# A change to a kernel

A Trainium2 kernel in raw Bass. Each change is traced through the code before it is run; then its result is given, and at the end why.

## The inputs

From the reference program:

~~~python
D_MODEL = 1024
BATCH = 1
SEQ = 512
DEPTH = 1
D_MIX = D_MODEL
ATT_WIDTH = D_MIX // 2
POOL_WIDTH = D_MIX - ATT_WIDTH
HEAD_DIM = 64
N_HEADS = ATT_WIDTH // HEAD_DIM
IDX_HEADS = 4
IDX_DIM = 64
IDX_ROPE_DIM = 32
INDEX_TOPK = 256
POOL_WINDOWS = (2, 4, 8, 16)
N_POOL_GROUPS = len(POOL_WINDOWS)
POOL_CH = POOL_WIDTH // N_POOL_GROUPS
D_FF = 2816
ROPE_THETA = 10000.0
NORM_EPS = 1e-6
Q_BLOCK = 128
IN_SPLITS = (ATT_WIDTH, ATT_WIDTH, ATT_WIDTH, IDX_HEADS * IDX_DIM, IDX_DIM, IDX_HEADS, POOL_WIDTH)
IN_COLS = sum(IN_SPLITS)
GRID_W = 64
CTX_LEN = 256
A_HEADS = 8
A_KV_HEADS = 2
A_GROUPS = A_HEADS // A_KV_HEADS
B_HEADS = 8
B_KV_HEADS = 2
B_GROUPS = B_HEADS // B_KV_HEADS
WINDOW = 128
BLOCK = 128
CONV_WIDTH = 3
LN_EPS = 1e-5
QK_EPS = 1e-6
N_MOD = 6
DEEPNORM_ALPHA = (2.0 * DEPTH) ** 0.25
DEEPNORM_BETA = (8.0 * DEPTH) ** -0.25
OFF_QA = 0
OFF_KA = OFF_QA + A_HEADS * HEAD_DIM
OFF_VA = OFF_KA + A_KV_HEADS * HEAD_DIM
OFF_QB = OFF_VA + A_KV_HEADS * HEAD_DIM
def setup_inputs(seed=0):
    out = dict(first_inputs(seed))
    for name, value in second_inputs(seed + 1).items():
        if name != "x":
            out[name + "_2"] = value
    return out
def setup_inputs(seed=0):
    import zlib
    import numpy as np
    out = dict(_drawn_inputs(seed))
    spreads = {}
    factors = {'ffn1_norm': 4.541,
     'mix_norm': 3.858,
     'q_norm': 8.0,
     'k_norm': 8.0,
     'ffn2_norm': 7.579,
     'ctx_2': 8.0,
     'c_ctx_2': 4.854,
     'b_mod_2': 6.121,
     'b_in_2': 8.0,
     'attn_sink_2': 8.0,
     'q_norm_g_2': 8.0,
     'k_norm_g_2': 8.0,
     'w_branch_a_2': 2.715,
     'w_branch_b_2': 3.194,
     'ln1_b_2': 2.873,
     'conv_b_2': 8.0,
     'ln2_b_2': 2.851}
    for name, (base, spread) in spreads.items():
        noise = np.random.default_rng([zlib.crc32(name.encode()), seed]).standard_normal(out[name].shape)
        drawn = base * np.exp(spread * noise) if base else spread * noise
        out[name] = jnp.asarray(drawn.astype(out[name].dtype))
    for name, factor in factors.items():
        out[name] = (out[name] * factor).astype(out[name].dtype)
    return out
~~~

## The kernel

This version passes the check below. Parts that the changes do not touch are left out, as marked.

~~~python
from contextlib import ExitStack
import numpy as np
import concourse.bass as bass
from concourse import mybir
F32 = mybir.dt.float32
F32R = mybir.dt.float32r
I32 = mybir.dt.int32
ALU = mybir.AluOpType
ACT = mybir.ActivationFunctionType
AX_X = mybir.AxisListType.X
P = 128
D = 1024
S = 512
# ... lines 14 to 20 left out
DH = 64
NH = 8
ATT = NH * DH
NKV = 2
# ... lines 25 to 40 left out
SLAB = 8 * P
# ... lines 42 to 62 left out
    before = np.where(col >= row, np.float32(0), neg)
    after = np.where(col <= row, np.float32(0), neg)
# ... lines 65 to 111 left out
def _build(nc, t, stack):
# ... lines 113 to 121 left out
    def ffn(name, gate, up, up_off, down):
        for n, (f0, nf) in enumerate(PARTS_OF[name]):
            stage(f"{name}_up{n}", 2 * nf, SLAB, lambda i, j, f0=f0: [
# ... lines 125 to 128 left out
    def columns(name, w, first, n):
        stage(name, n, SLAB, lambda i, j: [(0, kview(w)[:, :, bass.ds((i * 4 + j) * P + first, P)])])
# ... lines 131 to 135 left out
    stage("ctxkv", 4, SLAB, lambda i, j: [(0, kview(w_in2)[:, 4 * (j % 2):4 * (j % 2) + 4,
# ... lines 137 to 151 left out
    stage("merge", KT, SLAB, lambda i, j: [
# ... lines 153 to 170 left out
    def at(name, where, cols, dt=F32):
        room, first = where
        base, size = first_byte[room]
        assert (first + cols) * 4 <= size, (name, room)
        return nc.alloc_sbuf_tensor_at(name, [P, cols], dt, offset=base + first * 4)
# ... lines 176 to 180 left out
    region("stats", 3 * S)
    actH = at("actH", ("act", 0), KT * S, F32R)
    actL = at("actL", ("act", KT * S), KT * S, F32R)
    hidH = at("hidH", ("hid", 0), KT * S, F32R)
    hidL = at("hidL", ("hid", KT * S), KT * S, F32R)
    region("raw", SLOTS * SLAB)
    raw = at("raw", ("raw", 0), SLOTS * SLAB)
    region("high", SLOTS * SLAB)
    wH = at("wH", ("high", 0), SLOTS * SLAB, F32R)
    region("low", SLOTS * SLAB)
    wL = at("wL", ("low", 0), SLOTS * SLAB, F32R)
    region("const", N_CONST)
    const = at("const", ("const", 0), N_CONST)
    cols = sb("cols", 4 * P)
    ones = sb("ones", P)
    gain0 = sb("gain0", KT)
    zero = sb("zero", 1)
    rB = at("rB", ("stats", 0), S)
    acc = at("acc", ("stats", S), S)
    sq = at("sq", ("stats", 2 * S), S)
    rn = sb("rn", ST)
    small = sb("small", 4 * 64)
    modc = sb("modc", 48)
    modx = sb("modx", 16)
    silu_c = sb("silu_c", 16)
    gain1 = sb("gain1", 2 * DH)
    gain2 = sb("gain2", 2 * DH)
    region("rope", 4 * ST * DH + 512)
    ropeT = at("ropeT", ("rope", 0), 4 * ST * DH)
    biasx = at("biasx", ("rope", 4 * ST * DH), 512)
    sink = sb("sink", 2 * NH)
    kHA = at("kHA", ("kv", 0), NKV * (CTX + S), F32R)
    kHB = at("kHB", ("kv", 1536), NKV * (CTX + S), F32R)
    kLA = at("kLA", ("free", 8320 - NKV * (CTX + S)), NKV * (CTX + S), F32R)
    kLB = at("kLB", ("rope", 0), NKV * (CTX + S), F32R)
    vA = at("vA", ("kv", 3072), (CT + ST) * NKV * DH)
    vB = at("vB", ("kv", 3840), (CT + ST) * NKV * DH)
    pool_head = sb("pool_head", 16)
    inv_w = sb("inv_w", len(POOL_WINDOWS))
    k_scale = sb("k_scale", ST * NH)
    ssq = sb("ssq", 64)
    stat = sb("stat", 4 * 32)
    ln_col = sb("ln_col", 2 * KT)
    ln_mean = sb("ln_mean", 4 * ST)
    ln_out = sb("ln_out", 2 * KT)
    exp_of_zero = sb("exp_of_zero", 1)
    def cv(name):
        a, w = CONST[name]
        return const[:, a:a + w]
    ident = cv("ident")
    def col(name, n):
        g, first, _ = VEC[name]
        return cols[:, bass.ds(n + (g * P + first), 1)]
    g1 = at("g1", ("free", 0), S)
    sg = at("sg", ("free", S), S)
    ur = at("ur", ("free", 2 * S), S)
    h = at("h", ("free", 3 * S), S)
    xnat = at("xnat", ("hid", 0), ST * D)
    vec_rows = at("vec_rows", ("hid", ST * D), 4 * P)
    mod_raw = at("mod_raw", ("free", 4 * S), 4096)
    mod_acc = at("mod_acc", ("free", 4 * S + 4096), 1024)
    hcH = [at("hcH0", ("kv", 4 * S), 4 * CTX, F32R), at("hcH1", ("free", 12 * S + 9 * P), 4 * CTX, F32R)]
    hcL = [at("hcL0", ("hid", 6 * S), 4 * CTX, F32R), at("hcL1", ("hid", 14 * S), 4 * CTX, F32R)]
    ctx_nat = at("ctx_nat", ("kv", 0), CT * D)
    tA = at("tA", ("free", 0), S)
    tB = at("tB", ("free", S), S)
    u_pool = at("u_pool", ("free", 2 * S), 4 * S)
    work = at("work", ("free", 6 * S), 9 * P)
    v1 = at("v1", ("free", 6 * S + 9 * P), ST * ATT)
    pool_w = at("pool_w", ("free", 10 * S + 9 * P), 4 * P)
    kctx = at("kctx", ("kv", 0), 4 * P)
    rel = at("rel", ("free", 12 * S + 9 * P), 2 * S)
    qiT = at("qiT", ("hid", 0), 4 * S)
    kiT = at("kiT", ("hid", 4 * S), S)
    rel_room = [at(f"rel_i{n}", ("hid", n * S), S) for n in (5, 6, 7, 11, 12, 13, 14, 15)]
    pi = at("pi", ("hid", KT * S), ST * IDX_COLS)
    q1 = at("q1", ("hid", 0), ST * ATT)
    k1 = at("k1", ("hid", KT * S), ST * ATT)
    qT1 = at("qT1", ("kv", 4 * P), NH * P)
    kT1 = at("kT1", ("act", 0), 4 * S)
# ... lines 261 to 267 stand in the diff
    total2A = [at(f"total2A{n}", ("free", (ST + n) * S), S) for n in range(4)]
    total2B = [at(f"total2B{n}", ("kv", (n + 1) * S), S) for n in range(2)]
    total2B += [at(f"total2B{n + 2}", ("const", CONST["causal"][0] + n * S), S) for n in range(2)]
    shifted_q = [at(f"shifted_q{n}", ("stats", n * S), S, F32R) for n in range(3)]
    shifted_q += [at("shifted_q3", ("free", ST * 1536), S, F32R)]
    qB0 = at("qB0", ("raw", 3 * SLAB), NH * P, F32R)
    qA1 = at("qA1", ("raw", 2 * SLAB), NH * P, F32R)
    qB1 = at("qB1", ("raw", 0), NH * P, F32R)
    identR = at("identR", ("const", CONST["causal"][0]), P, F32R)
    maskR = at("maskR", ("const", CONST["sin2"][0]), 2 * P, F32R)
    neg_max = sb("neg_max", 20, F32R)
    unit = sb("unit", DH)
    nat = at("nat", ("free", 0), ST * 1536)
    bias2 = at("bias2", ("free", ST * 1536), 1536)
    tC = at("tC", ("free", ST * 1536 + 1536), 640)
    gates = at("gates", ("hid", 0), 16 * S)
    qA = at("qA", ("act", 0), NH * S, F32R)
    qB = at("qB", ("act", NH * S), NH * S, F32R)
    qA0 = at("qA0", ("const", CONST["cos1"][0]), NH * P, F32R)
    attnT = at("attnT", ("free", 0), 8 * S)
    attnL = at("attnL", ("free", 0), 8 * S, F32R)
    mA = at("mA", ("free", 2 * ST * ATT), S)
    mB = at("mB", ("free", 2 * ST * ATT + S), S)
    cg = at("cg", ("free", 0), 2 * S)
    cu = at("cu", ("free", 2 * S), 2 * S)
    h3 = at("h3", ("free", 6 * S), S)
    sq2 = at("sq2", ("free", 4 * S), 2 * S)
    dev = at("dev", ("free", 10 * S), 2 * S)
    early = at("early", ("free", 7 * S), S)
    ln2_gB = at("ln2_gB", ("kv", 0), D)
    ln2_bB = at("ln2_bB", ("kv", D), D)
    out_nat = at("out_nat", ("free", 8 * S), ST * D)
    aff = at("aff", ("free", 8 * S), 2 * HS)
    ps = stack.enter_context(nc.psum_tensor("ps", [P, 8, 512], F32))
    def sem(name):
        return stack.enter_context(nc.semaphore(name))
    x_in = [sem(f"x_in{n}") for n in range(2 * ST)]
    first_in = sem("first_in")
    vec_in, const_in, misc_in, ctx_in, bias_in = sem("vec_in"), sem("const_in"), sem("misc_in"), sem("ctx_in"), sem("bias_in")
    tables_in = sem("tables_in")
    late_gate = sem("late_gate")
    table_ready = sem("table_ready")
    v_late, v_block = sem("v_late"), sem("v_block")
    raw_in = [sem(f"raw_in{j}") for j in range(SLOTS)]
    mod_in = [sem(f"mod_in{q}") for q in range(2)]
    cleared = sem("cleared")
    hi_ready = sem("hi_ready")
    lo_ready = sem("lo_ready")
    slab_done = sem("slab_done")
    drained_v, drained_a = sem("drained_v"), sem("drained_a")
    v_step, a_step, p_step = sem("v_step"), sem("a_step"), sem("p_step")
    vec_T, cols_ready = sem("vec_T"), sem("cols_ready")
    gain_in, gain_T, gain_ready = sem("gain_in"), sem("gain_T"), sem("gain_ready")
    xT = sem("xT")
    act_hi = sem("act_hi")
    act_ready = sem("act_ready")
    hid_ready = sem("hid_ready")
    sq_ready = sem("sq_ready")
    acc_done = sem("acc_done")
    row_sum, rn_ready, row_bcast = sem("row_sum"), sem("rn_ready"), sem("row_bcast")
    stat_out = sem("stat_out")
    silu_ready = sem("silu_ready")
    h_ready, h_high = sem("h_ready"), sem("h_high")
    silu_c_ready = sem("silu_c_ready")
    mod_half, mod_sum, mod_cols = sem("mod_half"), sem("mod_sum"), sem("mod_cols")
    ctx_T, ctx_drained, hc_ready = sem("ctx_T"), sem("ctx_drained"), sem("hc_ready")
    kctx_ready = sem("kctx_ready")
    idx_rot, idx_T, idx_cols, idx_keys, idx_qk, idx_rel, idx_rel_used = (sem(n) for n in (
        "idx_rot", "idx_T", "idx_cols", "idx_keys", "idx_qk", "idx_rel", "idx_rel_used"))
    qi_zero = sem("qi_zero")
    scored = sem("scored")
    pooled, pool_mm, pool_hi, pool_lo = sem("pooled"), sem("pool_mm"), sem("pool_hi"), sem("pool_lo")
    k_scaled, k_rot = sem("k_scaled"), sem("k_rot")
    q_scaled, q_rot = sem("q_scaled"), sem("q_rot")
    exp_begun = sem("exp_begun")
    qk_sq, qk_rot, qk_T, qk_out = sem("qk_sq"), sem("qk_rot"), sem("qk_T"), sem("qk_out")
    att_qk, q2_rot, q2_T, q2_hi, q2_lo, k2_hi = (sem(n) for n in ("att_qk", "q2_rot", "q2_T", "q2_hi", "q2_lo", "k2_hi"))
    logit, probs, prob_T, probT_a, probT_v, pv, attn_out = (sem(n) for n in (
        "logit", "probs", "prob_T", "probT_a", "probT_v", "pv", "attn_out"))
    lg_done, lg_max, shift_ready, shift_T, shift_row = (sem(n) for n in (
        "lg_done", "lg_max", "shift_ready", "shift_T", "shift_row"))
    q_copied, sink_diag, tables2 = sem("q_copied"), sem("sink_diag"), sem("tables2")
    turned_qk, prob_ready, step_pv, added_p, added_v = (sem(n) for n in (
        "turned_qk", "prob_ready", "step_pv", "added_p", "added_v"))
# ... lines 352 to 381 left out
    def wide(T):
        return T >= ST
    def key_blocks(T):
        near = [b for b in range(T + 1, T + 4) if CT <= b < CT + ST]
        return list(range(CT + ST)) if wide(T) else near + list(range(CT))
    def mask_block(T, s):
        b = key_blocks(T)[s]
        return None if wide(T) or b not in (T + 1, T + 3) or b < CT else (T + 1, T + 3).index(b)
    STEPS2 = [(T, s) for T in range(TILES2) for s in range(len(key_blocks(T)))]
    STEP_OF = {ts: i for i, ts in enumerate(STEPS2)}
# ... lines 392 to 394 left out
    def room_of(n):
        T, head = divmod(n, NH)
        context, band = head // 4 * (CTX + S), cv("band")
        near, odd = context + CTX + (T - 1) * P, n % 2
        if wide(T):
# ... lines 400 to 409 left out
    def four(T):
        return slice(0, 5) if wide(T) else slice(DH, DH + 5)
# ... lines 412 to 480 left out
    flat = ps[:].rearrange("p b n -> p (b n)")
    def prob2(T, s, kv):
        ring, first = (prob2B, STEP_OF[ST, 0]) if wide(T) else (prob2A, 0)
        return ring[(STEP_OF[T, s] - first) % 4 * 2 + kv]
    def total2(T, kv):
        return (total2B if wide(T) else total2A)[T % 2 * 2 + kv]
# ... lines 487 to 489 left out
    def queries(T, kv):
        if T in QUERY_HOME:
            return four_heads(QUERY_HOME[T][:, kv * S:(kv + 1) * S])
        q = (qB if wide(T) else qA)[:].rearrange("p (m s) -> p m s", m=NH)
# ... lines 494 to 497 left out
    def added_to(T, s, kv):
        adds = [(t, e, v) for t, e in STEPS2 for v in range(NKV) if added_by_pool(t, e)]
        return adds.index((T, s, kv)) + 1
    def added_by_pool(T, s):
        return 0 < s < last_step(T) if wide(T) else True
# ... lines 503 to 508 left out
    def turned(n, branch):
# ... lines 510 to 515 left out
        high, low = ((b[:].rearrange("p (v s) -> p v s", v=NKV)) for b in ((kHA, kHB)[branch], (kLA, kLB)[branch]))
        if what == "c":
            return src, high[own, :, 0:CTX], low[own, :, 0:CTX], high[other, :, 0:CTX]
        src = ps[own, TURN_BANK[n], :]
        return src, high[own, h, CTX:], low[own, h, CTX:], high[other, h, CTX:]
# ... lines 521 to 532 left out
        for to, frm in ((0, half), (half, 0)):
# ... lines 534 to 558 left out
    def _(sp):
# ... lines 560 to 567 left out
        def slab(st, i, j, first=False):
            if not first:
                sp.wait_ge(lo_ready, (i * 4 + (st["base"] + j - 3)) * 2)
            if st["name"] == "merge" and isinstance(i, int) and i == 0 and j >= 2:
                sp.wait_ge(total_done, ST)
                if j == 3:
                    sp.wait_ge(turned_qk, 2 * STEP_OF[ST, last_step(ST)] + 2)
            if st["name"] == "merge" and i == 1 and j == 0:
                sp.wait_ge(turned_qk, 2 * STEP_OF[ST + 1, last_step(ST + 1)] + 2)
            for c, src, *rows in st["sources"](i, j):
                k, n = src.shape[1], src.shape[2]
                dst = raw[rows[0] if rows else slice(0, P), j * SLAB + c * P:j * SLAB + c * P + k * n].rearrange(
# ... lines 580 to 621 left out
    def _(pool):
# ... lines 623 to 629 left out
        def lows(st, i, then=None, slots=range(SLOTS), halves=(0, 1)):
            for j in slots:
                a, w = j * SLAB, st["width"]
# ... lines 633 to 685 left out
        def add_probs(T, e, kv):
            if not added_by_pool(T, e):
                return
            total, first = total2(T, kv), 1 if wide(T) else 0
            pool.wait_ge(prob_ready, 2 * STEP_OF[T, e] + kv + 1)
            if e > first:
                pool.wait_ge(added_p, added_to(T, e - 1, kv))
            elif not wide(T):
# ... lines 694 to 696 left out
            before = prob2(T, 0, kv) if wide(T) and e == first else total
            G.tensor_tensor(total[:], before[:], prob2(T, e, kv)[:], ALU.add).then_inc(added_p, 1)
# ... lines 699 to 702 left out
        for st in stages:
# ... lines 704 to 722 left out
            else:
# ... lines 724 to 735 left out
                if st["name"] == "merge":
# ... lines 737 to 741 left out
                    for kv in range(NKV):
                        sink_added(0, kv)
                    for T, e in STEPS2:
# ... lines 745 to 748 left out
                        for kv in range(NKV):
# ... lines 750 to 778 left out
    def _(pe):
# ... lines 780 to 795 left out
        def feature_tiles(name, opH, opL, ready, K=KT, drained=drained_v, after=None, late=None, peel=0, during=None, tail=None,
                          first=None, paired=False):
            st = stage_of[name]
            def body(i, js=range(SLOTS)):
                for j in js:
                    pe.wait_ge(drained, i * 4 + (drain_base[name] + j - 3))
                    for k in range(K):
# ... lines 803 to 806 left out
                        a = j * SLAB + k * P
# ... lines 808 to 831 left out
        def slab_pair(name, ready, K, after=None):
            st, d0 = stage_of[name], drain_base[name]
            for ks in (range(K - 1), (K - 1,)):
                for j in range(2):
                    for k in ks:
# ... lines 837 to 841 left out
                        a = j * SLAB + k * P
# ... lines 843 to 848 left out
        def token_tiles(name, width, bank0, before, after=None, tiles=None, inside=None, bank_free=None):
            st = stage_of[name]
            before()
            for j in range(SLOTS):
                for kk in range(2):
                    k, a = 2 * j + kk, j * SLAB + kk * width
# ... lines 855 to 901 left out
        def first_slabs():
# ... lines 903 to 919 left out
            for j in range(1, SLOTS):
                pe.wait_ge(drained_v, 4 + [X_BANK[m] for m in X_LAST].index(j) + 1)
                for k in range(KT):
                    if k in (0, KT // 2):
                        pe.wait_ge(lo_ready, j * 2 + (1 if k == 0 else 2))
                    a = j * SLAB + k * P
# ... lines 926 to 940 left out
        def token_halves(name, ready, K, seen, early, hook):
            st, d0 = stage_of[name], drain_base[name]
            slab_pair(name, ready, K)
            for j in range(2, SLOTS):
                pe.wait_ge(lo_ready, (st["base"] + j + 1) * 2)
                pe.wait_ge(drained_v, d0 + j - 3)
                for k in range(K):
                    a = j * SLAB + k * P
# ... lines 949 to 952 left out
            for half in range(2):
                for j in range(SLOTS):
# ... lines 955 to 959 left out
                    for k in range(K):
                        a = j * SLAB + k * P
# ... lines 962 to 989 left out
        def third_slabs():
            st, d0 = stage_of["f3_up0"], drain_base["f3_up0"]
            for half in range(2):
                for js in ((0, 1, 2), (3,)):
                    for k in range(KT):
                        for j in js:
# ... lines 996 to 1002 left out
                            a = j * SLAB + k * P
# ... lines 1004 to 1070 left out
        for j in range(SLOTS):
            pe.wait_ge(lo_ready, (st["base"] + j + 1) * 2)
            for kk in range(4):
                if (j, kk) == (2, 2):
                    row_sums(1)
                k, a = 4 * (j % 2) + kk, j * SLAB + kk * 256
# ... lines 1077 to 1112 left out
        for j in range(SLOTS):
            pe.wait_ge(lo_ready, (st["base"] + j + 1) * 2)
            pe.wait_ge(drained_v, drain_base["ctxkv"] + j + 1)
            for k in range(KT):
                a = j * SLAB + k * P
# ... lines 1118 to 1226 left out
        def logits2(n):
# ... lines 1228 to 1243 left out
            for key, w in pieces:
                out = flat[:, at_col:at_col + w]
                if wide(T):
# ... lines 1247 to 1252 left out
        def shift_rows(T, kv):
# ... lines 1254 to 1262 left out
            nc.tensor.transpose(flat[0:5, shift_col(T, kv):][:, 0:P], maxima_of(T, kv).bitcast(F32), ident).then_inc(shift_T, 1)
        def turned_logits(T, e, kv):
            i, a = STEP_OF[T, e], kv * (CTX + S) + key_blocks(T)[e] * P
            kH, kL, rows = (kHB, kLB, slice(0, P)) if wide(T) else (kHA, kLA, slice(0, DH + 5))
# ... lines 1267 to 1270 left out
            else:
                pe.wait_ge(prob_ready, 2 * i - 1 + kv)
# ... lines 1273 to 1282 left out
            mm.then_inc(turned_qk, 1)
        def step_values(T, e):
            v, b = (vB if wide(T) else vA), key_blocks(T)[e]
            pe.wait_ge(prob_ready, 2 * STEP_OF[T, e] + 2)
# ... lines 1287 to 1290 left out
            for kv, half in enumerate((lower, upper)):
                mm = product(ps[half, 7, :], v[:, b * NKV * DH + kv * DH:][:, 0:DH], prob2(T, e, kv)[:],
                             e == 0, e == last_step(T))
            mm.then_inc(step_pv, 1)
        def totals_spread(T):
            if wide(T):
                pe.wait_ge(added_v, 2 * (T - ST) + 2)
            else:
                pe.wait_ge(added_p, added_to(T, last_step(T), 1))
# ... lines 1300 to 1306 left out
        def second_attention():
            for T, e in STEPS2:
# ... lines 1309 to 1333 left out
                if (T, e) == STEPS2[-1]:
# ... lines 1335 to 1337 left out
        def out1_part(j, ks):
            for k in ks:
                if j == 0 and k < 4:
                    pe.wait_ge(hid_ready, NF + 4 + k + 1)
                a = j * SLAB + k * P
# ... lines 1343 to 1369 left out
        def turn2(n):
# ... lines 1371 to 1382 left out
            else:
                src = [kctx[:, (m % 2 * NKV + m // 2) * P:] for m in range(4)]
# ... lines 1385 to 1399 left out
        def merge_part(j, ks):
            pe.wait_ge(lo_ready, (merge_base + j + 1) * 2)
            for k in ks:
                if j == 0:
                    pe.wait_ge(attn_low, len(HIGHS) if k >= 4 else highs_to("tile", 3))
                a = j * SLAB + k * P
# ... lines 1406 to 1413 left out
        for before in LAST_VALUES[last_step(TILES2 - 1) + 1]:
# ... lines 1415 to 1419 left out
        for j in range(SLOTS):
            pe.wait_ge(lo_ready, (merge_base + 4 + j + 1) * 2)
            pe.wait_ge(drained_v, drain_base["merge"] + j + 1)
            for k in range(KT):
                a = j * SLAB + k * P
# ... lines 1425 to 1454 left out
    def _(act):
# ... lines 1456 to 1467 left out
        def split(st, i, j):
            if st is None:
                return
            a, w = j * SLAB, st["width"]
# ... lines 1472 to 1502 left out
        for k in range(KT):
            act.wait_ge(xT, k + 1)
            nc.scalar.activation(tile(actH, k), bank(X_BANK[k]), ACT.Copy, scale=gain0[:, k:k + 1]).then_inc(act_hi, 1)
# ... lines 1506 to 1544 left out
        def normed(name, gain, acc0):
            def drain(i, j):
                m = i * 4 + j
                act.wait_ge(drained_v, i * 4 + (drain_base[name] + j + 1))
                nc.scalar.activation(tile(actH, m), tile(x, m), ACT.Copy, scale=col(gain, m)).then_inc(act_hi, 1)
# ... lines 1550 to 1566 left out
        def token_stage(name, bank0, into, width, wait=None, first=None, order=range(ST)):
# ... lines 1568 to 1577 left out
            for q in order:
                if name == "v":
                    act.wait_ge(v_block, q + 1)
                nc.scalar.activation(into[:, q * width:(q + 1) * width], bank(bank0 + q, width), ACT.Copy,
                                     scale=rn[:, q:q + 1]).then_inc(drained_a, ST // len(order))
# ... lines 1583 to 1622 left out
        def pool_high(g):
            act.wait_ge(pool_mm, g + 1)
            nc.scalar.activation(tile(hidH, 4 + g), bank(POOL_BANK[g]), ACT.Copy,
                                 scale=col("pool_scale", g)).then_inc(pool_hi, 1)
# ... lines 1627 to 1633 left out
        def exps(n):
# ... lines 1635 to 1637 left out
            nc.scalar.activation(p, p, ACT.Exp, scale=-1.0, bias=stat[:, c:c + 1],
# ... lines 1639 to 1643 left out
        nc.scalar.activation(exp_of_zero[:], zero[:], ACT.Exp).then_inc(exp_begun, 1)
# ... lines 1645 to 1664 left out
        def modulated(i, j):
            m = i * 4 + j
            act.wait_ge(drained_v, i * 4 + (drain_base["f2_down2"] + j + 1))
            nc.scalar.activation(tile(actH, m), tile(x, m), ACT.Identity, scale=modc[:, bass.ds(m + 8, 1)],
                                 bias=modc[:, bass.ds(m, 1)]).then_inc(act_hi, 1)
        for n in range(len(PARTS)):
            slabs(f"f2_up{n}", 0, silu(f"f2_up{n}"), (lambda i: load_mod(i + 8)) if n == 0 else None)
            slabs(f"f2_down{n}", 0, nothing if n < 2 else modulated)
        for g in range(3):
            slabs(f"proj{g}", 0, nothing)
        def gate(i, j):
            act.wait_ge(slab_done, i * 4 + (stage_of["gates"]["base"] + j + 1))
            nc.scalar.activation(tile(gates, i * 4 + j), bank(j), ACT.Sigmoid,
                                 bias=col("b_gate", i * 4 + j)).then_inc(drained_a, 1)
        def turned_high(n, branch):
            act.wait_ge(q2_T, n + 1)
            src, high, _, copy = turned(n, branch)
            nc.scalar.activation(high, src, ACT.Copy).then_inc(q2_hi, 1)
            if copy is not None:
                nc.scalar.activation(copy, src, ACT.Copy).then_inc(k2_hi, 1)
        def last_gates(i):
            merge = stage_of["merge"]
            for piece in EARLY_PARTS[:6]:
                turned_high(*piece)
            gate(i, 0)
            act.wait_ge(lo_ready, merge["base"] * 2)
            for piece in EARLY_PARTS[6:9]:
                turned_high(*piece)
            queries_copied(0, 0)
            queries_copied(0, 1)
            gate(i, 1)
            split(merge, 0, 0)
            nc.scalar.activation(exp_of_zero[:], zero[:], ACT.Exp).then_inc(exp_begun, 1)
            turned_high(*EARLY_PARTS[9])
            split(merge, 0, 1)
            nc.scalar.activation(identR[:], ident, ACT.Copy).then_inc(tables2, 1)
            for n, a in enumerate((0, 2 * P)):
                nc.scalar.activation(maskR[:, n * P:(n + 1) * P], cv("band")[:, a:a + P], ACT.Copy).then_inc(tables2, 1)
            turned_high(*EARLY_PARTS[10])
            act.wait_ge(lo_ready, (merge["base"] + 1) * 2)
            for piece in EARLY_PARTS[11:]:
                turned_high(*piece)
            maxima_rounded(0, 0)
            gate(i, 2)
            sink_term(0, 0)
            maxima_rounded(0, 1)
            sink_term(0, 1)
        def maxima_rounded(T, kv):
            act.wait_ge(lg_max, T * NH + 4 * kv + 4)
            if T >= 2:
                act.wait_ge(shift_T, 2 * (T - 2) + kv + 1)
            a = T % 2 * NH + 4 * kv
            nc.scalar.activation(maxima_of(T, kv)[:, 1:5], stat[:, a:a + 4], ACT.Copy,
                                 scale=-(DH ** -0.5) if wide(T) else 1.0).then_inc(shift_ready, 1)
        def queries_copied(T, kv):
            rows = upper if wide(T) else lower
            if T >= 2:
                act.wait_ge(turned_qk, 2 * STEP_OF[T - 2, last_step(T - 2)] + kv + 1)
            act.wait_ge(q2_hi, parts_to(2 * T + 3 + kv, 0) if 0 < T < ST else parts_to(2 + kv, 0) if T == 0 else len(TURN_PARTS))
            nc.scalar.activation(four_heads(shifted_q[T % 2 * 2 + kv][rows, :]), queries(T, kv)[rows], ACT.Copy).then_inc(q_copied, 1)
        def sink_term(T, kv):
            a = 64 + T % 2 * NH + 4 * kv
            act.wait_ge(sink_sum, 2 * T + kv + 1)
            nc.scalar.activation(stat[:, a:a + 4], stat[:, a:a + 4], ACT.Exp).then_inc(sink_exp, 1)
            act.wait_ge(sink_exp, 2 * T + kv + 1)
            if T >= 2:
                act.wait_ge(total_done, T - 1)
            for m in range(4):
                ins = nc.scalar.activation(total2(T, kv)[:, m * P:(m + 1) * P], ident, ACT.Copy, scale=stat[:, a + m:a + m + 1])
            ins.then_inc(sink_diag, 1)
        def values_copied(T):
            act.wait_ge(step_pv, STEP_OF[T, last_step(T)] + 1)
            nc.scalar.activation(result(attnT, T), four_heads(bank(7)), ACT.Copy).then_inc(values_out, 1)
        def attended_high(what, n):
            act.wait_ge(attn_out, GROUPS1 + (ST if what == "tile" else n + 1))
            nc.scalar.activation(attended(actH, what, n), attended(attnT, what, n), ACT.Copy).then_inc(attn_high, 1)
        def turned_probs(T, e, kv):
            i = STEP_OF[T, e]
            act.wait_ge(turned_qk, 2 * i + kv + 1)
            if e + STEP_OF[T, 0] - STEP_OF[T // ST * ST, 0] >= 4:
                t, b = STEPS2[i - 4]
                act.wait_ge(step_pv, i - 3)
                if b == last_step(t) and wide(t):
                    act.wait_ge(added_v, 2 * (t - ST) + kv + 1)
# ... lines 1749 to 1754 stand in the diff
                    act.wait_ge(slab_done, stage_of["merge"]["base"])
# ... lines 1756 to 1763 stand in the diff
                if e in (1, 2) and T + 1 < TILES2:
                    queries_copied(T + 1, e - 1)
                if (T, e) in ROUNDED_AT:
                    maxima_rounded(T + 1, ROUNDED_AT[T, e])
                if e == last_step(T) and T + 1 < ST:
                    sink_term(T + 1, 0)
                if e == 0 and 0 < T < ST:
                    sink_term(T, 1)
                if e == 0 and T > 0:
                    values_copied(T - 1)
                for piece in HIGHS_AT.get((T, e), ()):
                    attended_high(*piece)
                if (T, e) in SPLIT_AT:
                    split(stage_of["merge"], 0, SPLIT_AT[T, e])
        nc.scalar.activation(exp_of_zero[:], zero[:], ACT.Sigmoid).then_inc(table_ready, 1)
        slabs("gates", 0, gate, last=last_gates)
        second_attention()
        values_copied(TILES2 - 1)
        attended_high(*HIGHS[-1])
        act.wait_ge(drained_a, drain_base["gates"] + 16)
        nc.scalar.activation(tile(gates, 15), tile(gates, 15), ACT.Sigmoid).then_inc(late_gate, 1)
        nc.scalar.activation(exp_of_zero[:], zero[:], ACT.Sqrt).then_inc(table_ready, 1)
        slabs("merge", 0, nothing)
        def square(e):
            act.wait_ge(centred, e + 1)
            if e >= 2:
                act.wait_ge(sq_added, e - 1)
            nc.scalar.activation(part(sq2, e), part(dev, e), ACT.Square).then_inc(sq_ready, 1)
        def affine(n):
            half, k = n // KT, n % KT
            act.wait_ge(normed_x, n + 1)
            if n >= 2:
                act.wait_ge(act_low, n - 1)
            for into, done in ((aff[:, (n % 2) * HS:][:, 0:HS], shifted), (half_of(actH, k, half), act_hi)):
                nc.scalar.activation(into, half_of(x, k, half), ACT.Identity, scale=ln_col[:, k:k + 1],
                                     bias=ln_col[:, KT + k:KT + k + 1]).then_inc(done, 1)
        out2, third = stage_of["out2"], stage_of["f3_up0"]
        split(out2, 1, 0)
        split(out2, 1, 1)
        square(0)
        split(out2, 1, 2)
        square(1)
        split(out2, 1, 3)
        for e in range(2, 8):
            square(e)
        def moment_root(half):
            act.wait_ge(ln_var, half + 1)
            nc.scalar.activation(small[:, 16 + 2 * half:18 + 2 * half], small[:, 2 * half:2 * half + 2],
                                 ACT.Sqrt).then_inc(ln_root, 1)
        split(third, 0, 0)
        moment_root(0)
        square(8)
        split(third, 0, 1)
        affine(0)
        affine(1)
        square(9)
        split(third, 0, 2)
        affine(2)
        affine(3)
        square(10)
        split(third, 0, 3)
        affine(4)
        square(11)
        for n in range(5, KT):
            affine(n)
        moment_root(1)
        nc.scalar.activation(exp_of_zero[:], zero[:], ACT.Silu).then_inc(table_ready, 1)
        for n in range(KT, 2 * KT):
            affine(n)
        def conv(name, n0):
            def drain(i, j):
                chan = i * 2 + (PARTS3[n0][0] + j // 2 + (NF if j % 2 else 0))
                buf = (cg, cu)[j % 2][:, (j // 2) * S:(j // 2 + 1) * S]
                act.wait_ge(slab_done, i * 4 + (stage_of[name]["base"] + j + 1))
                act.wait_ge(hid_ready, i * 2 + (2 * (NF + KT) + PARTS3[n0][0] + j // 2 - 1))
                nc.scalar.activation(buf, bank(j), ACT.Identity, scale=col("conv_w1", chan),
                                     bias=col("conv_b", chan)).then_inc(conv_c, 1)
                if j % 2:
                    gbuf = cg[:, (j // 2) * S:(j // 2 + 1) * S]
                    act.wait_ge(drained_v, i * 4 + (drain_base[name] + j))
# ... lines 1844 to 1853 left out
        def squared(n, first=0):
# ... lines 1855 to 1858 left out
            nc.scalar.activation(tile(sq2, p % 2)[:, first:], src, ACT.Square, scale=D ** -0.5,
                                 bias=ssq[:, 8 + q:9 + q], accum_out=ssq[:, 32 + n:33 + n]).then_inc(fin_sq, 1)
        def squared_early(q):
            nc.scalar.activation(early[:, q % 2 * 256:][:, 0:256], bank(4 + q, 256), ACT.Square, scale=D ** -0.5,
# ... lines 1863 to 1897 left out
    def _(dve):
# ... lines 1899 to 2020 left out
        def last_down(name, scale, gain, act0, hi0, sq0, acc0):
            st, d0 = stage_of[name], drain_base[name]
            link(V.memset(acc[:], 0.0))
            def body(i):
                for j in range(SLOTS):
                    m = i * 4 + j
                    dve.wait_ge(slab_done, i * 4 + (st["base"] + j + 1))
                    V.scalar_tensor_tensor(tile(x, m), bank(j), scale, tile(x, m), ALU.mult, ALU.add).then_inc(drained_v, 1)
# ... lines 2029 to 2082 left out
        kc = kctx[:].rearrange("p (q v b d) -> p q v b d", q=CT, v=NKV, b=2)
# ... lines 2084 to 2187 left out
        def masked(n, src):
# ... lines 2189 to 2192 left out
            V.tensor_tensor_reduce(out=prob_of(n)[:, 0:u["W"]], in0=src, in1=u["mask"],
                                   scale=-(DH ** -0.5), scalar=3e38, op0=ALU.add, op1=ALU.min,
# ... lines 2195 to 2226 left out
        def maximum(n):
            T, head = divmod(n, NH)
            at_col, pieces, mask = room_of(n)
            room = flat[:, at_col:at_col + sum(w for _, w in pieces)]
# ... lines 2231 to 2234 left out
            if wide(T):
                V.tensor_reduce(into, room, AX_X, ALU.max).then_inc(lg_max, 1)
            else:
                V.tensor_tensor_reduce(out=room, in0=room, in1=mask, scale=-(DH ** -0.5), scalar=sink[:, NH + head:][:, 0:1],
                                       op0=ALU.add, op1=ALU.min, accum_out=into).then_inc(lg_max, 1)
        def shift_spread(T, kv):
            rows, c = four(T), shift_col(T, kv)
            dve.wait_ge(shift_T, 2 * T + kv + 1)
            if T >= 2:
                dve.wait_ge(turned_qk, 2 * STEP_OF[T - 2, last_step(T - 2)] + kv + 1)
            V.tensor_tensor(four_heads(shifted_q[T % 2 * 2 + kv][rows, :]),
                            flat[0:5, c:c + P].unsqueeze(1).broadcast_to([5, 4, P]),
                            const[0:5, 1:5].unsqueeze(2).broadcast_to([5, 4, P]), ALU.mult).then_inc(shift_row, 1)
        def last_add(T, kv):
            e, total = last_step(T), total2(T, kv)
            dve.wait_ge(prob_ready, 2 * STEP_OF[T, e] + kv + 1)
            dve.wait_ge(added_p, added_to(T, e - 1, kv))
# ... lines 2252 to 2272 left out
        def second_attention():
            for T, e in STEPS2:
# ... lines 2275 to 2281 left out
                if e == 0 and wide(T - 1):
                    for kv in range(NKV):
# ... lines 2284 to 2291 left out
            for kv in range(NKV):
# ... lines 2293 to 2333 left out
        def pairs_of(q):
            return nat[:, q * 1536:][:, 0:(NH + NKV) * P].rearrange("p (h b d) -> p h b d", b=2, d=DH)
# ... lines 2336 to 2352 left out
        HB = NH + NKV
# ... lines 2354 to 2362 left out
        for q in range(ST):
# ... lines 2364 to 2366 left out
            for n, first, heads in ((0, 0, NH), (1, NH, NKV)):
# ... lines 2368 to 2370 left out
        def turned_low(n, branch):
            src, high, low, copy = turned(n, branch)
# ... lines 2373 to 2375 left out
            V.tensor_tensor(low, src, high.bitcast(F32), ALU.subtract).then_inc(q2_lo, 1)
# ... lines 2377 to 2555 left out
        def turned_sum(q, first, into, done):
            V.tensor_tensor_reduce(out=out_block(ST + q)[:, first:first + 256], in0=bank(4 + q, 256, first),
                                   in1=zero[:, 0:1].broadcast_to([P, 256]), scale=1.0, scalar=0.0, op0=ALU.add, op1=ALU.add,
# ... lines 2559 to 2664 left out
~~~

## The check

Each version is built for the chip and then run in the instruction-level simulator with its race detector on. The run must end, and the outputs must be finite and agree with the reference within bounds. A version can fail by a data race, a semaphore race, a deadlock, NaN or inf, wrong values, a read of memory that it has not written, or a refusal by the build. The simulator fills memory that was never written with NaN and refuses most reads of bytes that still belong to an earlier tile.

## Change 1, to the kernel above

~~~diff
--- before.py
+++ after.py
@@ -261,7 +261,8 @@
     attn1 = at("attn1", ("free", 2 * S), ST * ATT)
     prob1 = [at(f"prob1_{n}", ("act", 8 * S + n * 768), 768) for n in range(3)]
     probT1 = at("probT1", ("act", 8 * S + 3 * 768), 2 * 768)
-    prob2A = [at(f"prob2A{n}", (("high", "low")[n // 4], 2 * SLAB + n % 4 * S), S) for n in range(8)]
+    both2A = [at(f"both2A{n}", (("high", "low")[n // 2], 2 * SLAB + n % 2 * 2 * S), 2 * S) for n in range(4)]
+    prob2A = [both2A[n // 2][:, n % 2 * S:(n % 2 + 1) * S] for n in range(8)]
     prob2B = [at(f"prob2B{n}", ("free", 8 * S + n * S), S) for n in range(4)]
     prob2B += [at(f"prob2B{n + 4}", ("free", 8320 - NKV * (CTX + S) + n * S), S) for n in range(3)]
     prob2B += [at("prob2B7", ("kv", 0), S)]
@@ -1749,6 +1750,13 @@
                 else:
                     act.wait_ge(added_p, added_to(t, max(b, 1) if wide(t) else b, kv))
             nc.scalar.activation(prob2(T, e, kv)[:], bank(4 + kv), ACT.Exp, scale=DH ** -0.5).then_inc(prob_ready, 1)
+        def both_probs(T, e):
+            i = STEP_OF[T, e]
+            act.wait_ge(turned_qk, 2 * i + 2)
+            if i >= 4:
+                act.wait_ge(step_pv, i - 3)
+                act.wait_ge(added_p, added_to(*STEPS2[i - 4], 1))
+            nc.scalar.activation(both2A[i % 4][:], flat[:, 4 * S:6 * S], ACT.Exp, scale=DH ** -0.5).then_inc(prob_ready, 2)
         def second_attention():
             for T, e in STEPS2:
                 if (T, e) == (0, 0):
@@ -1756,8 +1764,11 @@
                     nc.scalar.activation(tile(gates, 15), bank(3), ACT.Identity, bias=col("b_gate", 15)).then_inc(drained_a, 1)
                 if e == 0 and ST <= T < ST + 3:
                     maxima_rounded(T, 1)
-                for kv in range(NKV):
-                    turned_probs(T, e, kv)
+                if wide(T):
+                    for kv in range(NKV):
+                        turned_probs(T, e, kv)
+                else:
+                    both_probs(T, e)
                 if (T, e) in TURN_AT:
                     for branch in range(2):
                         turned_high(TURN_AT[T, e], branch)
~~~

### Trace

1. The diff, in order.
- Hunk 1: `prob2A` stops being eight S-wide tensors. Four 2*S-wide tensors `both2A` are allocated in rooms `high` and `low`, and `prob2A` becomes eight views of them.
- Hunk 2: new `both_probs(T, e)` waits on `turned_qk`, `step_pv` and `added_p`, reads `flat[:, 4 * S:6 * S]`, writes `both2A[i % 4]` and adds 2 to `prob_ready`.
- Hunk 3: in ScalarE's `second_attention`, wide tiles keep the two `turned_probs` calls, while narrow tiles (T < ST) call `both_probs` once.

2. Addresses. The old tile n sat in `high` for n < 4 and `low` otherwise, at 2*SLAB + (n%4)*S. The new n=0 is `both2A[0]` columns 0:512, `high` 2*SLAB. n=3 is `both2A[1]` (`high`, 2*SLAB + 1024) columns 512:1024, giving 2*SLAB + 1536, which is the old 3*S. n=4 is `both2A[2]`, `low` 2*SLAB + 0. n=7 is `low` 2*SLAB + 1536. All eight match. The end is 2048 + 2048 = 4096 = SLOTS*SLAB with four slots, so the assertion in `at` holds. No bytes are added.

3. Does the ring lookup agree? `prob2` for narrow T returns index i%4*2+kv, and `prob2A[i%4*2+kv]` is `both2A[i%4]` at kv*S. `both_probs` writes all of `both2A[i % 4]`. For i=0, readers look at views 0 and 1; for i=7, 6 and 7; for i=17, 2 and 3, which is `both2A[1]`. The names line up. The readers apply `[:]` to a view, and views are already sliced again in this kernel, as in `cv("band")[:, a:a + P]`. The printed readers use nothing that only a tensor handle has.

4. PSUM source. `flat` is `p (b n)` with n=512, so columns 2048:3072 are banks 4 and 5, exactly `bank(4)` and `bank(5)`. Column 0:512 goes to kv 0 and 512:1024 to kv 1. Is one ScalarE read over two banks legal? The Trainium skill, "Advanced Engine Details and Errata", states that TRN2 allows reading several PSUM banks with one instruction. The free size of 1024 is under the 4K listed for ScalarE from PSUM. The output is fp32 in SBUF, 1024 elements on 128 partitions, equal in shape. The function, scale and absent bias are the same for both halves, so the values do not change.

5. Narrow step counts. With CT=2 and ST=4, `key_blocks` gives T=0: near 2,3 plus 0,1, four steps; T=1: five; T=2: five; T=3: near 4,5 plus two, four. Narrow steps are i=0..17, and the first wide step is i=18.

6. Read after write on the banks. Each `turned_logits` ends with `mm.then_inc(turned_qk, 1)` in kv order, so step i kv 1 brings 2i+2. `act.wait_ge(turned_qk, 2 * i + 2)` gives 2 at i=0, 16 at i=7 and 36 at i=17. Both banks are complete, the increment being attached to the matmul.

7. Could TensorE overwrite bank 4 while the joint read still runs? For step i+1 kv 0 the printed wait is `prob_ready >= 2(i+1) - 1 = 2i+1`. The semaphore now jumps from 2i to 2i+2 at completion of the joint instruction, so the wait passes only after both halves are read. For kv 1 it is 2i+2, the same event. At i=18 the waits are 35 and 36; the last narrow step brings 36. No bank conflict follows.

8. Deadlock question: does kv 1's product of step i need something that formerly followed kv 0's exponential alone? The printed waits for (i, kv 1) ask for 2i, supplied by step i-1. `step_values` asks for 2i+2 and increments `step_pv`, which `both_probs` wants only at step i+4, and `values_copied`, for a tile's last step, behind the exponential of step i+1. Nothing stood between the two old calls on ScalarE, so no other work moves behind the longer wait. `maxima_rounded` for narrow T+1 is issued from tile T's steps and `queries_copied(T + 1, e - 1)` at e=1,2 of tile T, both ahead of T+1's first step. `sink_term(T, 1)` feeds the totals and not the logits. The exact order of TensorE's loop (lines 1309 to 1333) is left out; the printed waits close no cycle.

9. Reuse of the probability tiles. The old condition for narrow T is e + STEP_OF[T,0] - STEP_OF[0,0] = i >= 4; the new one is `i >= 4`. `step_pv >= i-3` means the values of step i-4 are done: i=4 gives 1, i=17 gives 14. `added_p` is awaited at `added_to(*STEPS2[i - 4], 1)`. At i=4 this is (0,0,1), index 2; at i=17 STEPS2[13] is (2,4), index 28. `added_by_pool` is True for every narrow step, so the tuple exists. Each narrow (t, e, 1) comes after (t, e, 0) in the list. Does the larger count cover kv 0? Every increment of `added_p` comes from GpSimd's adds; reaching an even count 2(i-3) needs that many adds issued in list order. The eight cores can run on individually, but an instruction's increment follows all eight cores' completion; two increments per step from the one queue therefore cover both adds. The order shown for the printed `for kv in range(NKV)` agrees with the list.

10. Could that wait cycle? The add for step i-4 kv 1 needs `prob_ready >= 2(i-4)+2` and `added_p` for the prior step, and possibly the sink diagonal. At i=9 (T=2, e=0), the wait is for STEPS2[5], (1,1,1). Its total needs `sink_term(1, 1)`, issued after (1,0), i=4, hence earlier. At i=8, STEPS2[4] is (1,0,1), also needing that same term, issued already. At i=4 the target is (0,0,1), whose terms are issued in `last_gates`. No cycle.

11. First use of the rooms, i=0..3. The wait on 2i+2 `turned_qk` is stronger than the old pair's first one, and stands behind TensorE's earlier products in slots 2 and 3. No old wait is lost.

12. Other consumers of `prob_ready`. GpSimd asks 2i+kv+1; for kv 0 the odd value is passed by the jump, after both halves landed. VectorE's `last_add` concerns wide tiles: at i=23 it asks 47 and 48, and single increments resume from 36, so the count is right. Is an increment of 2 legal from compute? The skill's overview speaks of compute semaphores by 1, in contrast to DMA's 16; the passing kernel writes `.then_inc(drained_a, ST // len(order))`, an increment that is not fixed at 1. All `prob_ready` increments come from one engine in order, and no clear is added, so no wait is ambiguous.

13. Weighing. Layout, values and counts agree. The riskiest new access is the joint read of banks 4 and 5 against TensorE's next write; `pe.wait_ge(prob_ready, 2 * i - 1 + kv)` closes it. What remains is TensorE's omitted order and the builder's acceptance of an increment of 2. The forecast is a pass.

Verdict before the run: it passes the check (chance of passing: 88 in 100).

### Result

The version passed the check.

## Why change 1 passed

A near version read memory that it had not written, or went out of bounds:

~~~text
RuntimeError: Attempt to read data for sbuf tensor prob2A0_109 (id: 98) accessed memory that's potentially conflicting with
  - both2A0_117 (line 175, 
~~~

From that version to this one:

~~~diff
--- before.py
+++ after.py
@@ -262,6 +262,6 @@
     prob1 = [at(f"prob1_{n}", ("act", 8 * S + n * 768), 768) for n in range(3)]
     probT1 = at("probT1", ("act", 8 * S + 3 * 768), 2 * 768)
-    prob2A = [at(f"prob2A{n}", (("high", "low")[n // 4], 2 * SLAB + n % 4 * S), S) for n in range(8)]
     both2A = [at(f"both2A{n}", (("high", "low")[n // 2], 2 * SLAB + n % 2 * 2 * S), 2 * S) for n in range(4)]
+    prob2A = [both2A[n // 2][:, n % 2 * S:(n % 2 + 1) * S] for n in range(8)]
     prob2B = [at(f"prob2B{n}", ("free", 8 * S + n * S), S) for n in range(4)]
     prob2B += [at(f"prob2B{n + 4}", ("free", 8320 - NKV * (CTX + S) + n * S), S) for n in range(3)]
~~~

The version holds because the wide write and the later reads use one tensor. `both_probs` writes `both2A[i % 4][:]`. The readers reach the same bytes through `prob2(T, e, kv)`, whose entries are now slices, `both2A[n // 2][:, n % 2 * S:(n % 2 + 1) * S]`. Index i%4*2+kv selects `both2A[i%4]` at kv*S, so each reader finds its own half.

The near version allocated `prob2A{n}` and `both2A{n}` separately over the same offsets. Its message names a read of `prob2A0` conflicting with `both2A0`: data written under one name and read under another. The message reports the conflict between the two names; that the bytes were written under `both2A0` follows from `both_probs`. The changed `prob2A` line removes the second name. The message does not name the reading instruction; likely it is the first consumer of step 0's probabilities.

The synchronisation also holds. The joint read waits for `turned_qk` 2i+2. It raises `prob_ready` from 2i to 2i+2 on completion, and TensorE waits with `pe.wait_ge(prob_ready, 2 * i - 1 + kv)`, so step i+1 asks 2i+1 and 2i+2 before refilling banks 4 and 5. Reuse of a slot from i=4 waits for `step_pv` i-3 and `added_p` 2(i-3). The Trainium skill's page on advanced engine details and errata allows one instruction to read several PSUM banks. No chip run is shown.

The trace in hindsight. The forecast was right. Step 3 decided it: the joint write and its printed readers share `both2A`. Its wording compares indices and does not state the rule about two names for one set of bytes, which the near run exposes. Recounted: eighteen narrow steps, `turned_qk` 36 at i=17, waits 35 and 36 at i=18, index 28 for (2,4,1). Steps 8 and 10 rested partly on TensorE's left-out loop order, and step 9 on GpSimd's partly left-out loop. The pass settles, for build and simulator, that this order closes no cycle, that an increment of 2 is accepted, and that one read across banks 4 and 5 is accepted.

To carry over. When per-half writes merge into one wide write, check that the halves' readers use slices of the tensor written, not a second allocation at the same offsets. Then check that the merged increment still meets each intermediate wait only after both halves finish.
